# A change to a kernel

A Trainium2 kernel in Tile. Each change is traced through the code before it is run; then its result is given, and at the end why.

## The inputs

From the reference program:

~~~python
D_MODEL = 1024
BATCH = 1
SEQ = 512
DEPTH = 2
GRID_W = 64
CTX_LEN = 256
N_EVEN = (DEPTH + 1) // 2
N_ODD = DEPTH // 2
S5_WIDTH = D_MODEL // 2
S5_H = 16
S5_GROUPS = S5_WIDTH // S5_H
S5_P = 64
CONV_WIDTH = D_MODEL - S5_WIDTH
CONV_K = 31
IN_EVEN = S5_WIDTH + 2 * CONV_WIDTH
POOL_WINDOWS = (2, 4, 8, 16)
POOL_GROUPS = len(POOL_WINDOWS)
POOL_CH = D_MODEL // POOL_GROUPS
D_FF = 4 * D_MODEL
N_MOD = 6
EPS = 1e-6
DT_MIN = 1e-3
DT_MAX = 1e-1
LAMBDA_RE_MAX = -1e-4
kernel_name = 'hybrid_s5_conformer_pool_dit'
~~~

The reference program's inputs, by name, type and shape:

~~~text
x: float32 [1, 512, 1024]
c: float32 [1, 1024]
ctx: float32 [1, 256, 1024]
c_ctx: float32 [1024]
w_ada: float32 [2, 1024, 6144]
b_ada: float32 [2, 6144]
norm_mix_g: float32 [2, 1024]
norm_mlp_g: float32 [2, 1024]
w_in: float32 [1, 1024, 1536]
w_out: float32 [1, 1024, 1024]
s5_lam_re: float32 [1, 2, 32, 64]
s5_lam_im: float32 [1, 2, 32, 64]
s5_log_step: float32 [1, 2, 32]
s5_b_re: float32 [1, 2, 32, 64, 16]
s5_b_im: float32 [1, 2, 32, 64, 16]
s5_c_re: float32 [1, 2, 32, 16, 64]
s5_c_im: float32 [1, 2, 32, 16, 64]
s5_d: float32 [1, 512]
s5_w_glu: float32 [1, 512, 512]
conv_w: float32 [1, 31, 512]
conv_b: float32 [1, 512]
conv_ln_g: float32 [1, 512]
conv_ln_b: float32 [1, 512]
pool_w: float32 [1, 4, 256, 256]
pool_b: float32 [1, 4, 256]
pool_scale: float32 [1, 1024]
mlp_w1: float32 [2, 1024, 4096]
mlp_w2: float32 [2, 4096, 1024]
final_g: float32 [1024]
~~~

## The kernel

This version passes the check below. Parts that the changes do not touch are left out, as marked.

~~~python
import math
import numpy as np
import concourse.bass as bass
import concourse.tile as tile
from concourse import mybir
F32 = mybir.dt.float32
F32R = mybir.dt.float32r
I32 = mybir.dt.int32
AF = mybir.ActivationFunctionType
OP = mybir.AluOpType
PSUM = bass.MemoryType.PSUM
DRAM = bass.MemoryType.DRAM
D = 1024
L = 512
LC = 256
KT = 8
NG = 32
PH = 16
T = 8
NCH = L // T
NCC = LC // T
NJ = NCH + NCC
FF = 4096
EPS = 1e-6
CONVK = 31
WINS = (2, 4, 8, 16)
NLEV = 10
GQ = 4
NST = NG // GQ
VP = L + 31
X4 = L + 28
SLOT = 544
RING0 = (3, 2, 2)
RING1 = (4, 3, 3)
NTMP = 6
PACE = "000000001201010013323223210322001332222132021330"
ENG = dict(
# ... lines 38 to 46 left out
GLT = "mnsc"
WT = "cc"
YB = 1
AT = "c"
GWT = (("g", "g", "g", "g"), ("cv", "cv", "cv", "GT"))
REV = (1,)
CWH = ("h", "h", "h", "wraw")
WSEQ = ("1A", "0A", "0B", "1B")
NT = "m"
ZS = 1
UT = "smsmsmsm"
GTG = "mm"
KTG = "mn"
KQ = "P"
XQ = "P"
OQ = "P"
FOG = 2
FILL0 = ("v0 a3", "", "")
FILL = ("v1", "", "c0 v2 a2", "c1 c2 v3", "a3 y", "c3", "h k a4 n", "w7 z", "g w9 w9")
NREST = (1, 1, 1, 1, 2, 2, 2, 2)
NB = 16
LB = 5
CORD = ((), (), (), (0, 1), (2, 3, 4), (), (), (5, 6, 7))
SLOTS = dict(e=7, g=4, cv=3)
HALF = (slice(0, L // 2), slice(L // 2, L))
POOLSRC = (slice(0, 264), slice(264, L))
# ... lines 73 to 78 left out
GELU_C = 2.0 * math.sqrt(2.0 / math.pi)
SM = {}
# ... lines 81 to 85 left out
SMW = _o
def body(tc, I, out, dbg=None):
    nc = tc.nc
    V, S, G, PE = nc.vector, nc.scalar, nc.gpsimd, nc.tensor
    dma = nc.sync.dma_start
    def dq(t, i):
        return S.dma_start if t[i % len(t)] == "S" else dma
    def tt(e, o, a, b, op):
        e.tensor_tensor(o, a, b, op=op)
    def mul(e, o, a, b):
        e.tensor_tensor(o, a, b, op=OP.mult)
    def add(e, o, a, b):
        e.tensor_tensor(o, a, b, op=OP.add)
    def sub(e, o, a, b):
        e.tensor_tensor(o, a, b, op=OP.subtract)
    def ts(o, a, s1, op0, s2=None, op1=None):
        if s2 is None:
            V.tensor_scalar(o, a, s1, None, op0=op0)
        else:
            V.tensor_scalar(o, a, s1, s2, op0=op0, op1=op1)
    def stt(o, a, s, b, op0, op1):
        V.scalar_tensor_tensor(o, a, s, b, op0=op0, op1=op1)
    def f(ap):
        return ap.bitcast(F32)
    def E(what, i):
        t = ENG[what]
        return {"V": V, "G": G, "S": S}[t[i % len(t)]]
    def EC(what, i=0):
        return [E(what, 6 * i + k) for k in range(6)]
    def copy(e, o, a):
        if e is S:
            S.activation(o, a, AF.Copy)
        else:
            e.tensor_copy(o, a)
    def split(o_h, o_l, src, eh, el):
        copy(eh, o_h, src)
        sub(el, o_l, src, f(o_h))
    def mm3(ps, wh, wl, xh, xl, first, last):
        PE.matmul(ps, wh, xh, start=first, stop=False)
        PE.matmul(ps, wh, xl, start=False, stop=False)
        PE.matmul(ps, wl, xh, start=False, stop=last)
    with tc.tile_pool(name="persist", bufs=1) as P, tc.tile_pool(name="ps", bufs=1, space=PSUM) as PS:
        nh = P.tile([128, KT, L], F32R, name="nh")
        nl = P.tile([128, KT, L], F32R, name="nl")
        sm = P.tile([128, SMW], F32, name="sm")
        ident = P.tile([128, 128], F32, name="ident")
        ones = P.tile([128, 128], F32, name="ones")
        mod = P.tile([128, 2, 6, KT], F32, name="mod")
        def smv(n):
            o, w = SM[n]
            return sm[:, o:o + w]
# ... lines 137 to 139 left out
        def rsqrt_small(ps_ap, m, n, scale):
            x = P.tile([128, 4], F32, name="rs_x", tag="rs_x", bufs=2)[:m, :n]
            yi = P.tile([128, 4], I32, name="rs_y", tag="rs_y", bufs=2)[:m, :n]
            t = P.tile([128, 4], F32, name="rs_t", tag="rs_t", bufs=2)[:m, :n]
            y = f(yi)
            ts(x, ps_ap, scale, OP.mult, EPS, OP.add)
            ts(yi, x.bitcast(I32), -0.5, OP.mult, 1597463007.0, OP.add)
            for _ in range(3):
                mul(V, t, y, y)
                stt(t, x, -0.5, t, OP.mult, OP.mult)
                stt(y, t, 1.5, y, OP.add, OP.mult)
            return y
        def blocks(ntok):
            nj = -(-ntok // 128)
            while ntok % nj:
                nj += 1
            return nj, ntok // nj
        def bcast_rsqrt(sums, ntok, dim, tag="m"):
            nj, m = blocks(ntok)
            ps = bank("ps_ms", tag)
            for j in range(nj):
                for i, sq in enumerate(sums):
                    PE.matmul(ps[:m, j:j + 1], sq[:, j * m:(j + 1) * m], ones[:, 0:1], start=i == 0,
                              stop=i == len(sums) - 1)
            y = rsqrt_small(ps[:m, :nj], m, nj, 1.0 / dim)
            dg = tmp("dg")[:m, 0:ntok]
            mul(V, dg.rearrange("p (a b) -> p a b", a=nj), ident[:m, None, :m].to_broadcast([m, nj, m]),
                y[:, :, None].to_broadcast([m, nj, m]))
            pr = bank("ps_r", tag)
            PE.matmul(pr[:, :ntok], ones[:m], dg, start=True, stop=True)
            return pr[:, :ntok]
        def bank(nm, tag):
            return PS.tile([128, 512], F32, name=nm, tag=tag, bufs=dict(s=4, c=2, m=1, n=1)[tag])
        def tmp(nm, n=512, dt=F32):
            return P.tile([128, 512], dt, name=nm, tag="t", bufs=NTMP)[:, :n]
        def htile(nm, shape):
            return P.tile(shape, F32, name=nm, tag="H", bufs=1)
        dma(sm, I["sm"])
        G.memset(ones, 1.0)
        G.memset(ident, 0.0)
        G.affine_select(out=ident, in_=ident, compare_op=OP.not_equal, fill=1.0, base=0,
                        pattern=[[-1, 128]], channel_multiplier=1)
        class Ring:
            def __init__(self, pool, bufs):
                self.pool, self.bufs = pool, bufs
            def raw(self, src, shape):
                w = self.pool.tile([128] + list(shape), F32, name="wraw", tag="wraw", bufs=self.bufs[0])
                dma(w, src)
                return w
            def get(self, src, shape, eh=S, el=V):
                w = self.raw(src, shape)
                wh = self.pool.tile([128] + list(shape), F32R, name="whi", tag="whi", bufs=self.bufs[1])
                wl = self.pool.tile([128] + list(shape), F32R, name="wlo", tag="wlo", bufs=self.bufs[2])
                copy(eh, wh, w)
                a, b, c = (x if len(shape) == 2 else x.rearrange("p a b c d -> p (a b) c d") for x in (wl, w, wh))
                n = a.shape[1]
                for i in range(0, n, n // (2 if el is G else 1)):
                    sl = slice(i, i + n // (2 if el is G else 1))
                    sub(el, a[:, sl], b[:, sl], f(c[:, sl]))
                return wh, wl
        posr = smv("posr").rearrange("p (d r) -> p d r", d=4)
        posc = smv("posc").rearrange("p (d r) -> p d r", d=4)
        def load_x(t):
            for d0 in range(0, KT, 2):
                dma(t[:, d0:d0 + 2], I["xT"][:, d0:d0 + 2])
        def add_pos(e, t, d):
            hv = t[:, d].rearrange("p (r c) -> p r c", r=8)
            pe = posr[:, d, :, None] if d < 4 else posc[:, d - 4, None, :]
            add(e, hv, hv, pe.to_broadcast([128, 8, 64]))
        def sumsq(h, tk):
            n = tk.stop - tk.start
            acc = {}
            for d in range(KT):
                q = tmp("sq", n)
                S.activation(q, h[:, d, tk], AF.Square)
                c = E("sq", d)
                if c in acc:
                    add(E("sq", d), acc[c], acc[c], q)
                else:
                    acc[c] = q
            return list(acc.values())
        def norm_mod(h, tk, a, b, e):
            n = tk.stop - tk.start
            R = bcast_rsqrt(sumsq(h, tk), n, D)
            if "G" in ENG[e]:
                rb = tmp("rb", n)
                copy(S, rb, R)
            for d in range(KT):
                t = tmp("tn", n)
                x = E(e, d)
                mul(x, t, h[:, d, tk], rb if x is G else R)
                yield d, t, a(d), b(d)
        def mlp_norm(h, l, tk):
            for d, t, a, b in norm_mod(h, tk, lambda d: mod[:, l, 4, d:d + 1], lambda d: mod[:, l, 3, d:d + 1], "tn"):
                S.activation(t, t, AF.Identity, bias=b, scale=a)
                split(nh[:, d, tk], nl[:, d, tk], t, E("nc", d), E("nl", d))
        def out_proj(ring, h, d, parts, tk, tags="sc"):
            n = tk.stop - tk.start
            ps = bank("ps_o", tags[d % 2])[:, :n]
            for part in parts:
                wh, wl = ring.get(I["wout"][d, part], [4, 128], el=E("wo", 2 * d + part))
                for kt in range(4):
                    x = 4 * part + kt
                    mm3(ps, wh[:, kt], wl[:, kt], nh[:, x, tk], nl[:, x, tk],
                        part == parts[0] and kt == 0, part == parts[-1] and kt == 3)
            stt(h[:, d, tk], ps, mod[:, 0, 2, d:d + 1], h[:, d, tk], OP.mult, OP.add)
        def mixer0(P0):
            ring = Ring(P0, RING0)
            PG = P0.tile([128, 2, NG, T], F32, name="PG")
            PO = P0.tile([128, 2, NG, T], F32, name="PO")
            ph = P0.tile([128, 2, NLEV, NG], F32, name="ph")
            R8 = P0.tile([128, NG], F32, name="R8")
            EB = P0.tile([128, 2, NG, NB], F32, name="EB")
            Bb = P0.tile([128, 2, NG, PH], F32, name="Bb")
            Cc = P0.tile([128, 2, NG, PH], F32, name="Cc")
            dsk = P0.tile([PH, NG], F32, name="dsk")
            S2 = P0.tile([128, KT, 32], F32, name="S2")
            sel = P0.tile([128, 32], F32, name="sel")
            def w4(nm, tag, dt=F32, n=512):
                w = SLOT if tag == "cv" else 512
                return P0.tile([128, w], dt, name=nm, tag=tag, bufs=SLOTS[tag])[:, :n]
            lre = P0.tile([128, NG], F32, name="lre")
            lim = P0.tile([128, NG], F32, name="lim")
            lst = P0.tile([128, NG], F32, name="lst")
            dma(lst, I["lst"])
            dma(lre, I["lam"][:, 0])
            x0 = htile("x0", [128, KT, L])
            load_x(x0)
            ctx = P0.tile([128, KT, LC], F32, name="ctx", tag="A")
            G.memset(S2, 0.0)
            cs = P0.tile([128, 2, KT], F32, name="cs")
            cT = smv("c").rearrange("p (v k) -> p v k", v=2)
            S.activation(cs, cT, AF.Sigmoid)
            mul(V, S2[:, :, 0:2].rearrange("p k v -> p v k"), cT, cs)
            V.tensor_reduce(sel, ident.rearrange("p (j r) -> p r j", j=4), axis=mybir.AxisListType.X, op=OP.add)
            def ada_half(src):
                r = []
                for i in range(2):
                    w = w4("wah", "g")
                    dma(w.rearrange("p (k m) -> p k m", m=128), src[:, 4 * i:4 * i + 4])
                    r += [w[:, k * 128:k * 128 + 128] for k in range(4)]
                return r
            def ada_full(src):
                w = ring.raw(src, [KT, 128])
                return [w[:, k] for k in range(KT)]
            def ada_pe(srcs, ld, tag="n"):
                n = len(srcs)
                ws = [l(src) for l, src in zip(ld, srcs)]
                def go():
                    ps = bank("ps_ada", tag)
                    for i, w in enumerate(ws):
                        for kt in (0, 2, 4, 6, 1, 3, 5, 7):
                            j = kt // 2
                            PE.matmul(ps[32 * j:32 * j + 32, i * 128:i * 128 + 128], S2[:, kt, :], w[kt],
                                      start=kt % 2 == 0, stop=kt % 2 == 1, tile_position=(0, 32 * j))
                    a = P0.tile([128, 256], F32, name="ada", tag="ada", bufs=1)[:, :n * 128]
                    copy(S, a, ps[:, 0:n * 128])
                    p2 = ps[:, 256:256 + 2 * n]
                    for i in range(n):
                        PE.matmul(p2[:, 2 * i:2 * i + 2], a[:, i * 128:i * 128 + 128], sel[:, 0:2], start=True, stop=True)
                    return p2.rearrange("p (m v) -> p m v", v=2)
                return go
            scr = P0.tile([128, NG * 128], F32, name="scr", tag="U")
            used = [0]
            def small(n=NG, dt=F32):
                r = scr[:, used[0]:used[0] + n]
                used[0] += n
                return r.bitcast(dt) if dt is not F32 else r
            sx = P0.tile([128, 2, L], F32, name="sx", tag="ysb")
            Rs = [small(L), small(LC)]
            def norm_x():
                for d in range(KT):
                    add_pos(E("pos", d), x0, d)
                    if d < 2:
                        S.activation(sx[:, d], x0[:, d], AF.Square)
                    else:
                        q = w4("sq", "cv")
                        S.activation(q, x0[:, d], AF.Square)
                        add(V, sx[:, d % 2], sx[:, d % 2], q)
                add(V, sx[:, 0], sx[:, 0], sx[:, 1])
                copy(S, Rs[0], bcast_rsqrt([sx[:, 0]], L, D))
            def norm_c():
                qs = []
                for d in range(0, KT, 2):
                    q = w4("sq", "cv")
                    S.activation(q.rearrange("p (a b) -> p a b", a=2), ctx[:, d:d + 2], AF.Square)
                    if qs:
                        add(G, qs[0], qs[0], q)
                    qs.append(q)
                add(G, qs[0][:, 0:LC], qs[0][:, 0:LC], qs[0][:, LC:2 * LC])
                copy(S, Rs[1], bcast_rsqrt([qs[0][:, 0:LC]], LC, D))
            Br_, Bi_ = (P0.tile([128, NG * PH], F32, name="Bx", tag="K2", bufs=2) for _ in range(2))
            ux = [bank("ux", "s") for _ in range(4)]
            uc = [bank("uc", "c") for _ in range(2)]
            ab = P0.tile([128, KT, 2, 2], F32, name="ab")
            adas, wus = {}, {}
            def u_load(d):
# ... lines 337 to 345 left out
                if d == 3:
                    dma(Cc, I["C"])
                    dma(dsk, I["dsk"])
            def u_ada(d):
                p2 = adas[d]()
                bd = bada[:, 0].rearrange("p (m d) -> p m d", d=KT)[:, 0:2, d, None].to_broadcast([128, 2, 2])
                add(V, ab[:, d], p2, bd)
                ts(ab[:, d, 1], ab[:, d, 1], 1.0, OP.add, gv[:, 0, d:d + 1], OP.mult)
            whl = {}
            def u_mod(src, R, n, d, v, oh, ol, el):
                t = tmp("tn", n)
                mul(V, t, src, R)
                t2 = tmp("tm", n)
                S.activation(t2.rearrange("p (k c) -> p k c", k=T), t.rearrange("p (c k) -> p k c", k=T),
                             AF.Identity, bias=ab[:, d, 0, v:v + 1], scale=ab[:, d, 1, v:v + 1])
                split(oh, ol, t2, V, el)
            def u_mm(xh, xl, d, dst):
                wh, wl = whl[d]
                for i, ps in enumerate(dst):
                    ks = slice(128 * i, 128 * i + 128)
                    PE.matmul(ps, xh[:, ks], wh, start=d == 0, stop=False)
                    PE.matmul(ps, xh[:, ks], wl, start=False, stop=False)
                    PE.matmul(ps, xl[:, ks], wh, start=False, stop=d == KT - 1)
            def w_step(d):
                whl[d] = w4("wuh", "e", F32R), w4("wul", "e", F32R)
                split(*whl[d], wus[d], S, V)
            def x_step(d):
                u_mod(x0[:, d], Rs[0], L, d, 0, nh[:, d], nl[:, d], E("ul", d))
                u_mm(nh[:, d], nl[:, d], d, ux)
            def c_step(d):
                c2 = w4("c2", "cv", F32R)
                ch, cl = c2[:, 0:LC], c2[:, LC:2 * LC]
                u_mod(ctx[:, d], Rs[1], LC, d, 1, ch, cl, E("ucl", d))
                u_mm(ch, cl, d, uc)
            def expm(x, n, e_out, em_out):
                ki, kf, fr, p = small(n, I32), small(n), small(n), small(n)
                ts(x, x, -87.0, OP.max, 88.0, OP.min)
                ts(ki, x, LOG2E, OP.mult)
                V.tensor_copy(kf, ki)
                stt(fr, kf, -LN2H, x, OP.mult, OP.add)
                stt(fr, kf, -LN2L, fr, OP.mult, OP.add)
                ts(p, fr, 1.0 / math.factorial(7), OP.mult)
                for i in range(6, 0, -1):
                    stt(p, p, 1.0 / math.factorial(i), fr, OP.add, OP.mult)
                ts(ki, kf, 127.0, OP.add, 8388608.0, OP.mult)
                s = f(ki)
                if e_out is not None:
                    stt(e_out, p, 1.0, s, OP.add, OP.mult)
                if em_out is not None:
                    ts(em_out, s, -1.0, OP.add)
                    mul(V, p, p, s)
                    add(V, em_out, em_out, p)
            def cmul(e, orr, oi, ar, ai, br, bi, t):
                mul(e[0], orr, ar, br)
                mul(e[1], t, ai, bi)
                sub(e[2], orr, orr, t)
                mul(e[3], oi, ar, bi)
                mul(e[4], t, ai, br)
                add(e[5], oi, oi, t)
            dt_, a2, ea, em = small(), small(2 * NG), small(2 * NG), small(2 * NG)
            PW = small(2 * (T + 1) * NG).rearrange("p (r k q) -> p r k q", r=2, q=NG)
            def discretise():
                ts(lre, lre, -1e-4, OP.min)
                expm(lst, NG, dt_, None)
                mul(V, a2[:, 0:NG], lre, dt_)
                ts(a2[:, NG:2 * NG], a2[:, 0:NG], float(T), OP.mult)
                expm(a2, 2 * NG, ea, em)
                V.tensor_copy(R8, ea[:, NG:2 * NG])
                NA = 2 * NG
# ... lines 415 to 418 left out
                V.tensor_copy(mf, mi)
                stt(ang, mf, -PI2A, ang, OP.mult, OP.add)
                stt(ang, mf, -PI2B, ang, OP.mult, OP.add)
                stt(ang, mf, -PI2C, ang, OP.mult, OP.add)
                ts(ang, ang, 0.5, OP.mult)
                mul(V, z, ang, ang)
                ts(sn, z, 1.0 / math.factorial(13), OP.mult)
                for i in (11, 9, 7, 5, 3):
                    stt(sn, sn, (-1.0) ** ((i - 1) // 2) / math.factorial(i), z, OP.add, OP.mult)
                stt(sn, sn, 1.0, ang, OP.add, OP.mult)
                ts(co, z, 1.0 / math.factorial(12), OP.mult)
                for i in (10, 8, 6, 4, 2):
                    stt(co, co, (-1.0) ** (i // 2) / math.factorial(i), z, OP.add, OP.mult)
                ts(co, co, 1.0, OP.add)
                stt(ph[:, 1, 0:2].rearrange("p a b -> p (a b)"), sn, 2.0, co, OP.mult, OP.mult)
                stt(cm1, sn, -2.0, sn, OP.mult, OP.mult)
                ts(ph[:, 0, 0:2].rearrange("p a b -> p (a b)"), cm1, 1.0, OP.add)
                tph = small(2 * NG).rearrange("p (a b) -> p a b", a=2)
                for lv in range(2, LB + 2):
                    cmul(EC("ph"), ph[:, 0, lv], ph[:, 1, lv], ph[:, 0, lv - 1], ph[:, 1, lv - 1], ph[:, 0, lv - 1],
                         ph[:, 1, lv - 1], tph[:, 0])
                n, one, two = LB + 2, slice(LB, LB + 2), LB + 1
                pr, pi = (ph[:, x, two, None, :].to_broadcast([128, 2, NG]) for x in (0, 1))
                cmul(EC("ph"), ph[:, 0, n:n + 2], ph[:, 1, n:n + 2], ph[:, 0, one], ph[:, 1, one], pr, pi, tph)
                cmul(EC("ph"), ph[:, 0, n + 2], ph[:, 1, n + 2], ph[:, 0, n + 1], ph[:, 1, n + 1], ph[:, 0, LB],
# ... lines 444 to 453 left out
                while n < T:
                    pr, pi = (PW[:, x, n][:, None, :].to_broadcast([128, n, NG]) for x in (0, 1))
                    cmul([V] * 6, PW[:, 0, n + 1:2 * n + 1], PW[:, 1, n + 1:2 * n + 1], PW[:, 0, 1:n + 1],
                         PW[:, 1, 1:n + 1], pr, pi, tpw[:, :n * NG].rearrange("p (a b) -> p a b", a=n))
                    n *= 2
                den, t1, cfr, cfi = small(), small(), small(), small()
                mul(V, den, lre, lre)
                mul(V, t1, lim, lim)
                add(V, den, den, t1)
                V.reciprocal(den, den)
                mul(V, cfr, lmr, lre)
                mul(V, t1, lmi, lim)
                add(V, cfr, cfr, t1)
                mul(V, cfr, cfr, den)
                mul(V, cfi, lmi, lre)
                mul(V, t1, lmr, lim)
                sub(V, cfi, cfi, t1)
                mul(V, cfi, cfi, den)
                for ri in range(2):
                    copy(S, PG[64:128, ri], PW[64:128, ri, 7::-1, :].rearrange("p a b -> p b a"))
                    copy(S, PG[0:64, ri], PW[0:64, ri, 0:8, :].rearrange("p a b -> p b a"))
                    copy(S, PO[0:64, ri], PW[0:64, ri, 1:9, :].rearrange("p a b -> p b a"))
                    copy(S, PO[64:128, ri], PW[64:128, ri, 8:0:-1, :].rearrange("p a b -> p b a"))
                return cfr, cfi
            def discretise_b(cfr, cfi):
                def bc(ap):
                    return ap[:, :, None].to_broadcast([128, NG, PH])
                def gh(t):
                    return t.rearrange("p (g h) -> p g h", g=NG)
                t = gh(w4("tb", "cv")[:, :512])
                cmul(EC("bb"), Bb[:, 0], Bb[:, 1], gh(Br_), gh(Bi_), bc(cfr), bc(cfi), t)
            def phases():
                te = small(NG * NB // 2)
                G.memset(EB[:, 0, :, 0:1], 1.0)
                G.memset(EB[:, 1, :, 0:1], 0.0)
                n, lv = 1, 1
                while n < NB:
                    pr, pi = (ph[:, x, lv, :, None].to_broadcast([128, NG, n]) for x in (0, 1))
                    cmul(EC("eb"), EB[:, 0, :, n:2 * n], EB[:, 1, :, n:2 * n], EB[:, 0, :, 0:n], EB[:, 1, :, 0:n], pr, pi,
                         te[:, 0:NG * n].rearrange("p (q m) -> p q m", q=NG))
                    n *= 2
                    lv += 1
            def step_params(st):
                qs = slice(GQ * st, GQ * st + GQ)
                if st % 3 == 2:
                    Or, Oi = (hslice(2 * CWN + i * OW, OW).rearrange("p (q t h) -> p q t h", q=GQ, t=T + 2) for i in range(2))
                    Kt = hslice(2 * CWN + 2 * OW, GQ * T * PH)
                else:
                    Or, Oi = (P0.tile([128, GQ, T + 2, PH], F32, name=n, tag=n, bufs=2) for n in ("Or", "Oi"))
                    Kt = P0.tile([128, GQ * T * PH], F32, name="Kt", tag="K2", bufs=2)
                Kt = Kt.rearrange("p (q m) -> p q m", q=GQ)
                def pk(ap):
                    return ap[:, qs, :, None].to_broadcast([128, GQ, T, PH])
                def hk(ap):
                    return ap[:, qs, None, :].to_broadcast([128, GQ, T, PH])
                def v4(t):
                    return t.rearrange("p (q k h) -> p q k h", q=GQ, k=T)
                gr = w4("gr", "g")
                gi = w4("gi", "g")
                t = v4(w4("tg", "g"))
                cmul(EC("g", st), v4(gr), v4(gi), pk(PG[:, 0]), pk(PG[:, 1]), hk(Bb[:, 0]), hk(Bb[:, 1]), t)
                GT = P0.tile([128, GQ, 2, 128], F32, name="GT", tag="GT", bufs=1)
                for qp in range(GQ // 2):
                    ps = bank("ps_g", GTG[qp])
                    for q2 in range(2):
                        for ri in range(2):
                            qq = qp * 2 + q2
                            PE.transpose(ps[:, (q2 * 2 + ri) * 128:(q2 * 2 + ri + 1) * 128],
                                         (gr, gi)[ri][:, qq * 128:(qq + 1) * 128], ident)
                    copy(S, GT[:, qp * 2:qp * 2 + 2].rearrange("p a b c -> p (a b c)"), ps)
                Er = P0.tile([128, GQ, NJ], F32, name="Er", tag="Er", bufs=2)
                Ei = P0.tile([128, GQ, NJ], F32, name="Ei", tag="Ei", bufs=2)
                te = w4("te", "g")
                copy(S, Er[:, :, 0:NB], EB[:, 0, qs])
                copy(S, Ei[:, :, 0:NB], EB[:, 1, qs])
                na = NJ // NB - 1
                full = [128, GQ, na, NB]
                pr, pi = (ph[:, x, LB:LB + na, qs].rearrange("p a q -> p q a")[:, :, :, None].to_broadcast(full) for x in (0, 1))
                er, ei = (EB[:, x, qs, None, :].to_broadcast(full) for x in (0, 1))
                cmul(EC("e", st), *(t[:, :, NB:NJ].rearrange("p q (a b) -> p q a b", a=na) for t in (Er, Ei)), er, ei, pr, pi,
                     te[:, 0:GQ * na * NB].rearrange("p (q a b) -> p q a b", q=GQ, a=na))
                Rt = P0.tile([128, GQ, NJ], F32, name="Rt", tag="Rt", bufs=1)
                G.memset(Rt[:, :, 0:1], 0.0)
                copy(S, Rt[:, :, 1:NJ], R8[:, qs][:, :, None].to_broadcast([128, GQ, NJ - 1]))
                t = v4(w4("to", "g"))
                om = slice(1, T + 1)
                cmul(EC("o", st), Or[:, :, om], Oi[:, :, om], pk(PO[:, 0]), pk(PO[:, 1]), hk(Cc[:, 0]), hk(Cc[:, 1]), t)
                S.activation(Oi[:, :, om], Oi[:, :, om], AF.Copy, scale=-1.0)
                for lo, x in ((0, 0), (64, T + 1)):
                    copy(S, Or[lo:lo + 64, :, x], Cc[lo:lo + 64, 0, qs])
                    S.activation(Oi[lo:lo + 64, :, x], Cc[lo:lo + 64, 1, qs], AF.Copy, scale=-1.0)
                kf, kb = bank("ps_k", KTG[0]), bank("ps_k", KTG[1])
                for qq in range(GQ):
                    q = GQ * st + qq
                    for lo, ps, t0 in ((0, kf, 0), (64, kb, 2)):
                        for ri, Ox in ((0, Or), (1, Oi)):
                            PE.matmul(ps[32 * qq:32 * qq + PH, 0:T * PH],
                                      Bb[lo:lo + 64, ri, q],
                                      Ox[lo:lo + 64, qq, t0:t0 + T].rearrange("p a b -> p (a b)"), start=ri == 0,
                                      stop=ri == 1, tile_position=(lo, 32 * qq))
                n = (T - 1) * PH
                stage = P0.tile([PH, GQ, 15 * PH], F32, name="stage", tag="stage", bufs=1)
                for qq in range(GQ):
                    r = slice(32 * qq, 32 * qq + PH)
                    copy(S, stage[:, qq, 0:n], kb[r, 0:n])
                    copy(S, stage[:, qq, n:], kf[r, 0:T * PH])
                    q = GQ * st + qq
                    stt(stage[:, qq, n:n + PH], ident[0:PH, 0:PH], dsk[:, q:q + 1], stage[:, qq, n:n + PH], OP.mult, OP.add)
                    add(V, stage[:, qq, n:n + PH], stage[:, qq, n:n + PH], kb[r, n:n + PH])
                for k in range(T):
                    dq(KQ, k)(Kt[16 * k:16 * k + 16], stage[:, :, PH * k:PH * k + T * PH])
                return dict(Or=Or, Oi=Oi, Kt=Kt, GT=GT, Er=Er, Ei=Ei, Rt=Rt)
            def step_main(st, W, ysb):
                q0 = GQ * st
                vs = []
                for ri in range(2):
                    ps = bank("ps_v", "s")
                    for qq in range(GQ):
                        o = ps[:, qq * NJ:(qq + 1) * NJ]
                        g = W["GT"][:, qq, ri]
                        PE.matmul(o[0:64], g[:, 0:64], U[:, q0 + qq, 0:NJ], start=True, stop=True, tile_position=(0, 0))
                        PE.matmul(o[64:128], g[:, 64:128], U[:, q0 + qq, 127:31:-1], start=True, stop=True,
                                  tile_position=(0, 64))
                    vs.append(ps[:, 0:GQ * NJ].rearrange("p (q j) -> p q j", q=GQ))
                def wj(nm, n=NJ):
                    return w4(nm, "e")[:, 0:GQ * n].rearrange("p (q j) -> p q j", q=GQ)
                def wpair(nm):
                    t = w4(nm, "e").rearrange("p (x q j) -> p x q j", x=2, q=GQ)
                    return t[:, 0], t[:, 1]
                rr, ri_, tv, tw = wj("rr"), wj("ri"), wj("tv"), wj("tw")
                mul(V, rr, vs[0], W["Er"])
                mul(V, tv, vs[1], W["Ei"])
                add(E("ra", 2 * st), rr, rr, tv)
                mul(V, ri_, vs[1], W["Er"])
                mul(V, tw, vs[0], W["Ei"])
                sub(E("ra", 2 * st + 1), ri_, ri_, tw)
                def fl(x):
                    return x.rearrange("p q j -> p (q j)")
                V.tensor_tensor_scan(fl(rr), fl(W["Rt"]), fl(rr), initial=0.0, op0=OP.mult, op1=OP.add)
                V.tensor_tensor_scan(fl(ri_), fl(W["Rt"]), fl(ri_), initial=0.0, op0=OP.mult, op1=OP.add)
                js = slice(NCC - 1, NJ - 1)
                sc = wpair("sc")
                for i, (a, b, op) in enumerate((("Er", "Ei", OP.subtract), ("Ei", "Er", OP.add))):
                    (x, y), s_ = wpair("ua"), sc[i]
                    mul(E("um", 4 * st + 2 * i), x, W[a][:, :, js], rr[:, :, js])
                    mul(E("um", 4 * st + 2 * i + 1), y, W[b][:, :, js], ri_[:, :, js])
                    if REV[st % len(REV)]:
                        tt(E("ua", 4 * st + 2 * i), x, x, y, op)
                        copy(S, s_[0:64], x[0:64])
                        copy(S, s_[64:128, :, NCH - 1::-1], x[64:128])
                    else:
                        tt(E("ua", 4 * st + 2 * i), s_[0:64], x[0:64], y[0:64], op)
                        tt(E("ua", 4 * st + 2 * i + 1), s_[64:128, :, NCH - 1::-1], x[64:128], y[64:128], op)
                ps = bank("ps_y", "s")
                for i in range(GQ // 2):
                    for x in range(3):
                        for gh in range(2):
                            qq = i * 2 + gh
                            lh = (U[:, q0 + qq, NCC:NJ], sc[0][:, qq], sc[1][:, qq])[x]
                            rh = (W["Kt"][:, qq], W["Or"][:, qq, 1:T + 1].rearrange("p a b -> p (a b)"),
                                  W["Oi"][:, qq, 1:T + 1].rearrange("p a b -> p (a b)"))[x]
                            PE.matmul(ps[64 * gh:64 * gh + 64, i * 128:(i + 1) * 128], lh, rh, start=x == 0,
                                      stop=x == 2, tile_position=(0, 64 * gh))
                ni = GQ // 2
                i0 = (st % (NST // 2)) * ni
                S.activation(ysb[:, :, i0:i0 + ni].rearrange("p k i h -> p i k h"),
                             ps[:, 0:ni * 128].rearrange("p (i k h) -> p i k h", i=ni, k=T), AF.Copy)
            def y_out(bb, ysb):
                xs = [w4("yx", "e"), w4("yx", "e")]
                for k4 in range(2):
                    ps = bank("ps_t", "s")
                    for k in range(4):
                        PE.transpose(ps[:, k * 128:(k + 1) * 128],
                                     ysb[:, k4 * 4 + k].rearrange("p i h -> p (i h)"), ident)
                    for gh in range(2):
                        dst = xs[gh].rearrange("p (c k) -> p k c", k=T)[:, k4 * 4:k4 * 4 + 4]
                        src = ps.rearrange("p (k g c) -> p g k c", k=4, g=2)[:, gh]
                        copy(S, dst, src)
                for gh in range(2):
                    x = xs[gh]
# ... lines 634 to 644 left out
            def vgt(j):
                pss = []
                for m in range(2):
                    wh, wl = ring.get(I["win_vg"][2 * j + m], [KT, 128], el=E("wv", 2 * j + m))
                    ps = bank("ps_vg", "c")
                    for kt in range(KT):
                        mm3(ps, wh[:, kt], wl[:, kt], nh[:, kt], nl[:, kt], kt == 0, kt == KT - 1)
# ... lines 652 to 660 left out
            def conv(j, vp):
# ... lines 662 to 664 left out
                CW = hslice(j % 2 * CWN, CWN) if CWH[j] == "h" else P0.tile([128, CWN], F32, name="CW", tag=CWH[j], bufs=RING0[0])
                CW = CW.rearrange("p (a b c) -> p a b c", a=4, b=8)
                mul(G, CW.rearrange("p a b c -> p (a b) c"), cw[:, j, :, None].to_broadcast([128, 32, 32]),
                    sel[:, None, :].to_broadcast([128, 32, 32]))
                ps = bank("ps_cv", "c")
                for tg in range(8):
                    for cg in range(4):
                        PE.matmul(ps[32 * cg:32 * cg + 32], CW[:, cg, tg], x4[:, cg, 4 * tg:4 * tg + L],
                                  start=tg == 0, stop=tg == 7, tile_position=(0, 32 * cg))
                c = cvt[:, 4 * X4 + j * L:4 * X4 + (j + 1) * L]
                S.activation(c, ps, AF.Identity, bias=cv[:, 0, j:j + 1])
                return c
            def conv_norm(cacc):
# ... lines 678 to 680 left out
                add(G, s, s, t)
                pm = bank("ps_mu", NT)
                PE.matmul(pm, ones, s, start=True, stop=True)
                mu = tmp("mu")
                S.activation(mu, pm, AF.Copy, scale=1.0 / 512)
# ... lines 686 to 695 left out
                R = bcast_rsqrt([s2], L, 512, NT)
# ... lines 697 to 705 left out
            def gt_tile():
                return P0.tile([128, GQ * 256], F32R, name="gw", tag="GT", bufs=1)[:, 0:512]
            def glu_load():
                for j in range(4):
                    w = ring.raw(I["wglu"][j], [4, 128]).rearrange("p a b -> p (a b)")
                    wh, wl = (w4("gw", t[j], F32R) if t[j] != "GT" else gt_tile() for t in GWT)
                    split(wh, wl, w, S, E("wg", j))
                    gw.append([t.rearrange("p (a b) -> p a b", a=4) for t in (wh, wl)])
            def glu_gate():
                pss = [bank("ps_gl", GLT[j]) for j in range(4)]
                def mms(j, ks, terms, first, last):
                    wh, wl = gw[j]
                    for k in ks:
                        for i, t in enumerate(terms):
                            PE.matmul(pss[j], wl[:, k] if t == "l" else wh[:, k], nl[:, k] if t == "x" else nh[:, k],
                                      start=first and k == ks[0] and i == 0, stop=last and k == ks[-1] and i == len(terms) - 1)
                for j in range(4):
                    mms(j, (0, 1), "hlx", True, False)
                for j in range(4):
                    mms(j, (2, 3), "hl", False, False)
                glu = []
                for j in range(4):
# ... lines 728 to 736 left out
            QS = []
# ... lines 738 to 761 left out
            Z = P0.tile([96, NG, T, PH], F32, name="Z", tag="A")
            U = P0.tile([128, NG, 128], F32, name="U", tag="U")
# ... lines 764 to 783 left out
            CWN = 4 * 8 * 32
            OW = GQ * (T + 2) * PH
            def hslice(o, n):
                return hx[:, o:o + n]
            cvt = P0.tile([128, 4 * X4 + 4 * L], F32, name="cvt", tag="A")
            x4 = cvt[:, 0:4 * X4].rearrange("p (c t) -> p c t", c=4)
            cw = smv("cw").rearrange("p (j x) -> p j x", j=4)
            def ada_rest(m, d):
                p2 = ada_pe([I["wada0b"][m - 2, d], I["wada0b"][m - 2, d + 1]], (ada_full, ada_full), AT)()
                add(V, mod[:, 0, m, d:d + 2], p2[:, :, 0], bada[:, 0, m * KT + d:m * KT + d + 2])
# ... lines 794 to 830 left out
            for st in range(NST):
                if st % (NST // 2) == 0:
                    ysbs.append(P0.tile([128, T, 8, PH], F32, name="ysb", tag=("ysb", "ysb2")[st * 2 // NST if YB == 2 else 0]))
# ... lines 834 to 841 left out
        with tc.tile_pool(name="pre", bufs=1) as P0:
            EPOS = (V, G, V, G, V, G, V, G)
            h, oparts = mixer0(P0)
        with tc.tile_pool(name="main", bufs=1, reuse_waits="tile") as M:
            crow = M.tile([128, D], F32, name="crow", tag="junk")
            csil = M.tile([128, D], F32, name="csil", tag="csil")
# ... lines 848 to 856 left out
            def ada_dve(l, m, d, idx):
                w = ring.raw(I["wadaT"][idx], [D])
                junk = M.tile([128, D], F32, name="junk", tag="junk", bufs=1)
                r = M.tile([128, 1], F32, name="adr", tag="adr", bufs=4)
                V.scalar_tensor_tensor(junk, w, 1.0, csil, op0=OP.mult, op1=OP.mult, accum_out=r)
                ts(mod[:, l, m, d:d + 1], r, bada[:, l, m * KT + d:m * KT + d + 1], OP.add)
            def take(pace=list(PACE)):
                for _ in range(int(pace.pop(0)) if pace else len(jobs)):
                    if jobs:
                        jobs.pop(0)()
            def big(nm, shape, dt=F32R):
                return M.tile([128, 8 * 528], dt, name=nm, tag=nm[:2], bufs=2)[:, 0:math.prod(shape)].rearrange(
                    "p (%s) -> p %s" % ((" ".join("abcdef"[:len(shape)]),) * 2),
                    **dict(zip("abcdef", shape)))
            hid = {}
            def up(l, q, tk=slice(0, L), el="w"):
# ... lines 873 to 876 left out
                for i in range(8):
# ... lines 878 to 881 left out
                    t = M.tile([128, 512], F32, name="rl", tag="rl", bufs=3)[:, :n]
# ... lines 883 to 888 left out
                    take()
            def down(l, q, tk=slice(0, L), el="w"):
                n = tk.stop - tk.start
                hh, hl = hid[q]
                for d in range(KT):
                    wh, wl = ring.get(I["w2"][l, q, d], [8, 128], el=E(el, d))
                    ps = bank("ps_2", "sc"[d % 2])[:, :n]
                    for i in range(8):
                        mm3(ps, wh[:, i], wl[:, i], hh[:, i, tk], hl[:, i, tk], i == 0, i == 7)
                    stt(h[:, d, tk], ps, mod[:, l, 5, d:d + 1], h[:, d, tk], OP.mult, OP.add)
                    take()
            def run(l, order):
                for fn, q in order:
                    fn(l, q)
                    if fn is down:
                        del hid[q]
            def fin_sc(l, m, gi):
                ts(mod[:, l, m], mod[:, l, m], 1.0, OP.add)
                mul(V, mod[:, l, m], mod[:, l, m], gv[:, gi])
            gs = M.tile([128, 2, KT], F32, name="gs")
            def fin_pool():
                mul(V, gs[:, 0], mod[:, 1, 2], smv("psc"))
                mul(V, gs[:, 1], gs[:, 0], smv("pb"))
            mlp_norm(h, 0, HALF[1])
            dma(crow, I["crow"].to_broadcast([128, D]))
            S.activation(csil, crow, AF.Sigmoid)
            mul(V, csil, csil, crow)
# ... lines 916 to 922 left out
            PWT = (("junk", "csil"), ("pw0", "pw1"))
            pw = []
            for i in range(2):
                w = ring.raw(I["pw"][2 * i:2 * i + 2].rearrange("g p m k c -> p g m k c"), [2, 2, 2, 128])
                pw.append([M.tile([128, 2, 2, 2, 128], F32R, name="pw", tag=t, bufs=1) for t in PWT[i]])
                split(*pw[i], w, S, V)
            xps = M.tile([128, KT, 288], F32, name="xps")
            G.memset(xps[:, :, 8:16], 0.0)
            G.memset(xps[:, :, 280:288], 0.0)
            def pool_half(x):
                src, tk = POOLSRC[x], HALF[x]
                n, ns = tk.stop - tk.start, src.stop - src.start
                for d, t, a, b in norm_mod(h, src, lambda d: mod[:, 1, 1, d:d + 1], lambda d: mod[:, 1, 0, d:d + 1], "tp"):
# ... lines 936 to 940 left out
                    if x:
                        copy(S, xp[:, 16:32], xp[:, 264:280])
                    S.activation(xp[:, 16 + 16 * x:16 + 16 * x + ns], t, AF.Identity, bias=b, scale=a)
                    S.activation(h[:, d, src], h[:, d, src], AF.Identity, bias=gs[:, 1, d:d + 1])
                    lo = (16, 24)[x] - left
                    cur, w, width = xp[:, lo:lo + n + win - 1], 1, n + win - 1
                    while w < win:
                        width -= w
                        nxt = M.tile([128, 272], F32, name="xs", tag="xs", bufs=3)[:, :width]
# ... lines 950 to 952 left out
                    y = tmp("py", n)
                    x0 = xp[:, lo + left:lo + left + n]
                    stt(y, cur, 1.0 / win, x0, OP.mult, OP.subtract)
                    ne, o = (left, 0) if x == 0 else (right, n - right)
                    if ne:
                        tm = M.tile([128, 8], F32, name="pe", tag="pe", bufs=2)[:, :ne]
# ... lines 959 to 961 left out
                for gi in range(4):
                    wh, wl = (p[:, gi % 2] for p in pw[gi // 2])
                    for m in range(2):
                        d = 2 * gi + m
                        ps = bank("ps_p", "mn"[d % 2])[:, :n]
                        for k2 in range(2):
                            mm3(ps, wh[:, m, k2], wl[:, m, k2], nh[:, 2 * gi + k2, tk], nl[:, 2 * gi + k2, tk],
                                k2 == 0, k2 == 1)
                        stt(h[:, d, tk], ps, gs[:, 0, d:d + 1], h[:, d, tk], OP.mult, OP.add)
            up(0, 3, POOLSRC[0])
            down(0, 2, POOLSRC[0])
# ... lines 973 to 987 left out
            for tk in HALF:
# ... lines 989 to 993 left out
                R = bcast_rsqrt(sums, n, D)
                for i, d in enumerate(range(0, KT, FOG)):
                    t = h[:, d:d + FOG, tk]
                    mul(V, t, t, R[:, None, :].to_broadcast([128, FOG, n]))
                    dq(OQ, i)(out[:, d:d + FOG, tk], t)
EDGE = {0: (0, 0, 0), 1: (1, 3, 0), 2: (4, 8, 0), 3: (11, 19, 0)}
def edge(gi, side, n, cnt):
    base = EDGE[gi][side]
    return cnt[:, base:base + n]
def edge_table():
    tab = np.zeros(32, np.float32)
    for gi, win in enumerate(WINS):
        left = win // 2
        right = win - 1 - left
        for t in range(left):
            tab[EDGE[gi][0] + t] = 1.0 / (min(t + right, L - 1) - max(t - left, 0) + 1)
        for i in range(right):
            t = L - right + i
            tab[EDGE[gi][1] + i] = 1.0 / (min(t + right, L - 1) - max(t - left, 0) + 1)
    return tab
def pos_tables():
    quarter = D // 4
    omega = (1.0 / (10000.0 ** (np.arange(quarter, dtype=np.float32) / quarter))).astype(np.float32)
    def emb(n):
        ang = np.arange(n, dtype=np.float32)[:, None] * omega[None, :]
        e = np.concatenate([np.sin(ang), np.cos(ang)], axis=-1).astype(np.float32)
        return np.ascontiguousarray(e.T.reshape(4, 128, n).transpose(1, 0, 2)).reshape(128, 4 * n)
    return emb(8), emb(64)
def layout(inp):
    a = {k: np.asarray(v) for k, v in inp.items()}
    X = {}
    def feat(v):
        return v.reshape(-1, 128).T
    X["xT"] = a["x"][0].T.reshape(KT, 128, L).transpose(1, 0, 2)
    X["ctxT"] = a["ctx"][0].T.reshape(KT, 128, LC).transpose(1, 0, 2)
    X["crow"] = a["c"].reshape(1, D)
    posr, posc = pos_tables()
    parts = {
        "c": np.concatenate([feat(a["c"][0]), feat(a["c_ctx"])], axis=1),
        "bada": np.concatenate([feat(a["b_ada"][0]), feat(a["b_ada"][1])], axis=1),
        "g": np.concatenate([feat(v) for v in (a["norm_mix_g"][0], a["norm_mlp_g"][0], a["norm_mix_g"][1],
                                               a["norm_mlp_g"][1], a["final_g"])], axis=1),
        "posr": posr, "posc": posc,
        "cw": np.pad(a["conv_w"][0], ((0, 1), (0, 0))).reshape(8, 4, 4, 4, 32).transpose(1, 4, 2, 3, 0).reshape(128, 128),
        "cv": np.concatenate([feat(a["conv_b"][0]), feat(a["conv_ln_g"][0]), feat(a["conv_ln_b"][0])], axis=1),
        "pb": feat(a["pool_b"][0].reshape(-1)), "psc": feat(a["pool_scale"][0]),
        "cnt": np.broadcast_to(edge_table()[None], (128, 32)),
    }
    X["sm"] = np.concatenate([parts[n] for n in SM], axis=1)
    wa = a["w_ada"].reshape(2, KT, 128, 6, KT, 128)
    X["wada0"] = wa[0][:, :, 0:2].transpose(3, 2, 1, 0, 4)
    X["wada0b"] = wa[0][:, :, 2:5].transpose(2, 3, 1, 0, 4)
    wt = a["w_ada"].transpose(0, 2, 1)
    X["wadaT"] = np.concatenate([wt[0, 5 * D:].reshape(KT, 128, D), wt[1].reshape(6 * KT, 128, D)], axis=0)
    perm = [(2 * bb + gh) * 8 + i for bb in range(2) for i in range(8) for gh in range(2)]
    win = a["w_in"][0]
    wu = win[:, :512].reshape(KT, 128, NG, PH)[:, :, perm]
    X["win_u"] = wu.reshape(KT, 128, 512)
    wv = win[:, 512:].reshape(KT, 128, 2, 4, 128)
    X["win_vg"] = wv[:, :, ::-1].transpose(3, 2, 1, 0, 4).reshape(8, 128, KT, 128)
    X["wout"] = a["w_out"][0].reshape(2, 4, 128, KT, 128).transpose(3, 0, 2, 1, 4)
    X["wglu"] = a["s5_w_glu"][0].reshape(4, 128, 4, 128).transpose(2, 1, 0, 3)
    def lanes(v):
        return v[0][:, perm].transpose(0, 2, 1).reshape(128, NG)
    X["lam"] = np.stack([lanes(a["s5_lam_re"]), lanes(a["s5_lam_im"])], axis=1)
    ls = a["s5_log_step"][0][:, perm]
    X["lst"] = np.broadcast_to(ls[:, None, :], (2, 64, NG)).reshape(128, NG)
    def bl(v):
        return v[0][:, perm].transpose(0, 2, 1, 3).reshape(128, NG * PH)
    def cl(v):
        return v[0][:, perm].transpose(0, 3, 1, 2).reshape(128, NG, PH)
    X["B"] = np.stack([bl(a["s5_b_re"]), bl(a["s5_b_im"])], axis=1)
    X["C"] = np.stack([cl(a["s5_c_re"]), cl(a["s5_c_im"])], axis=1)
    dg = a["s5_d"][0].reshape(NG, PH)[perm]
    X["dsk"] = dg.T
    X["pw"] = a["pool_w"][0].reshape(4, 2, 128, 2, 128).transpose(0, 2, 3, 1, 4)
    X["w1"] = a["mlp_w1"].reshape(2, KT, 128, 32, 128).transpose(0, 3, 2, 1, 4)
    X["w2"] = a["mlp_w2"].reshape(2, 4, 8, 128, KT, 128).transpose(0, 1, 4, 3, 2, 5)
    return {k: np.ascontiguousarray(v) for k, v in X.items()}
def kernel(**inputs):
    import concourse.bacc as _bacc
    import concourse.tile as _tile
    from concourse.bass_utils import run_bass_kernel_spmd as _run
    nc = _bacc.Bacc("TRN2", target_bir_lowering=False, num_devices=1)
    X = layout(inputs)
    arrays, aps = {}, {}
    for name, v in X.items():
        arrays[f"in_{name}"] = v
        aps[name] = nc.dram_tensor(f"in_{name}", v.shape, mybir.dt.from_np(v.dtype), kind="ExternalInput").ap()
    o = nc.dram_tensor("out_0", (128, KT, L), F32, kind="ExternalOutput").ap()
    with _tile.TileContext(nc, schedule_with_timeline_sim=True) as tc:
        body(tc, aps, o)
    r = _run(nc, [arrays], core_ids=[0])
    y = r.results[0]["out_0"]
    return np.ascontiguousarray(y.transpose(2, 1, 0).reshape(1, L, D))
~~~

## The check

Each version is built for the chip and then run in the instruction-level simulator with its race detector on. The run must end, and the outputs must be finite and agree with the reference within bounds. A version can fail by a data race, a semaphore race, a deadlock, NaN or inf, wrong values, a read of memory that it has not written, or a refusal by the build. The simulator fills memory that was never written with NaN and refuses most reads of bytes that still belong to an earlier tile. Tile gives a tile its slot at its first write; tiles of one tag take their slots in the order in which the code first writes them, while other ready work may be reordered; a deadlock over slots is found when the kernel is built.

## Change 1, to the kernel above

~~~diff
--- before.py
+++ after.py
@@ -253,6 +253,7 @@
             Bb = P0.tile([128, 2, NG, PH], F32, name="Bb")
             Cc = P0.tile([128, 2, NG, PH], F32, name="Cc")
             dsk = P0.tile([PH, NG], F32, name="dsk")
+            Dd = P0.tile([PH, NG, PH], F32, name="Dd")
             S2 = P0.tile([128, KT, 32], F32, name="S2")
             sel = P0.tile([128, 32], F32, name="sel")
             def w4(nm, tag, dt=F32, n=512):
@@ -481,6 +482,7 @@
                 def gh(t):
                     return t.rearrange("p (g h) -> p g h", g=NG)
                 t = gh(w4("tb", "cv")[:, :512])
+                mul(V, Dd, ident[0:PH, None, 0:PH].to_broadcast([PH, NG, PH]), dsk[:, :, None].to_broadcast([PH, NG, PH]))
                 cmul(EC("bb"), Bb[:, 0], Bb[:, 1], gh(Br_), gh(Bi_), bc(cfr), bc(cfi), t)
             def phases():
                 te = small(NG * NB // 2)
@@ -542,24 +544,21 @@
                 for lo, x in ((0, 0), (64, T + 1)):
                     copy(S, Or[lo:lo + 64, :, x], Cc[lo:lo + 64, 0, qs])
                     S.activation(Oi[lo:lo + 64, :, x], Cc[lo:lo + 64, 1, qs], AF.Copy, scale=-1.0)
-                kf, kb = bank("ps_k", KTG[0]), bank("ps_k", KTG[1])
+                n = (T - 1) * PH
+                kk = bank("ps_k", KTG[0])
+                stage = P0.tile([PH, GQ, 15 * PH], F32, name="stage", tag="stage", bufs=1)
                 for qq in range(GQ):
                     q = GQ * st + qq
-                    for lo, ps, t0 in ((0, kf, 0), (64, kb, 2)):
+                    r = slice(32 * qq, 32 * qq + PH)
+                    for lo, c0, t0 in ((64, 0, 2), (0, n, 0)):
                         for ri, Ox in ((0, Or), (1, Oi)):
-                            PE.matmul(ps[32 * qq:32 * qq + PH, 0:T * PH],
-                                      Bb[lo:lo + 64, ri, q],
-                                      Ox[lo:lo + 64, qq, t0:t0 + T].rearrange("p a b -> p (a b)"), start=ri == 0,
-                                      stop=ri == 1, tile_position=(lo, 32 * qq))
-                n = (T - 1) * PH
-                stage = P0.tile([PH, GQ, 15 * PH], F32, name="stage", tag="stage", bufs=1)
-                for qq in range(GQ):
-                    r = slice(32 * qq, 32 * qq + PH)
-                    copy(S, stage[:, qq, 0:n], kb[r, 0:n])
-                    copy(S, stage[:, qq, n:], kf[r, 0:T * PH])
-                    q = GQ * st + qq
-                    stt(stage[:, qq, n:n + PH], ident[0:PH, 0:PH], dsk[:, q:q + 1], stage[:, qq, n:n + PH], OP.mult, OP.add)
-                    add(V, stage[:, qq, n:n + PH], stage[:, qq, n:n + PH], kb[r, n:n + PH])
+                            PE.matmul(kk[r, c0:c0 + T * PH], Bb[lo:lo + 64, ri, q],
+                                      Ox[lo:lo + 64, qq, t0:t0 + T].rearrange("p a b -> p (a b)"),
+                                      start=lo == 64 and ri == 0, stop=False, tile_position=(lo, 32 * qq),
+                                      skip_group_check=True)
+                    PE.matmul(kk[r, n:n + PH], ident[0:PH, 0:PH], Dd[:, q], start=False, stop=True,
+                              tile_position=(0, 32 * qq), skip_group_check=True)
+                    copy(S, stage[:, qq], kk[r, 0:15 * PH])
                 for k in range(T):
                     dq(KQ, k)(Kt[16 * k:16 * k + 16], stage[:, :, PH * k:PH * k + T * PH])
                 return dict(Or=Or, Oi=Oi, Kt=Kt, GT=GT, Er=Er, Ei=Ei, Rt=Rt)
@@ -1074,7 +1073,7 @@
     import concourse.bacc as _bacc
     import concourse.tile as _tile
     from concourse.bass_utils import run_bass_kernel_spmd as _run
-    nc = _bacc.Bacc("TRN2", target_bir_lowering=False, num_devices=1)
+    nc = _bacc.Bacc("TRN2", target_bir_lowering=False, num_devices=1, dynamic_dma_scratch_size=2048)
     X = layout(inputs)
     arrays, aps = {}, {}
     for name, v in X.items():
~~~

### Trace

1. The diff, hunk by hunk.
- Hunk 1: new SBUF tile `Dd` [16, 32, 16] fp32 in `P0`, 32·16·4 = 2048 bytes per partition.
- Hunk 2: one VectorE `mul` in `discretise_b` writes `Dd` from `ident` and `dsk`.
- Hunk 3: PSUM tiles `kf` (tag m) and `kb` (tag n) become one tile `kk` (tag `KTG[0]` = m). For each `qq`, five matmuls form one group: two at tile row 64 into columns 0:128, two at tile row 0 into columns 112:240, one identity matmul into columns 112:128. One ScalarE copy into `stage` replaces two copies, an `stt` and an `add`. All five carry `skip_group_check=True`.
- Hunk 4: `dynamic_dma_scratch_size=2048` on the builder.

2. `Dd`: is it written before it is read, with the right values?
`Dd[p, g, h] = ident[p, h] · dsk[p, g]`, the diagonal matrix of `dsk[:, g]`. Both inputs are SBUF, start at partition 0 and cover 16 partitions, so they share a quadrant. `dsk` is written by `dma(dsk, I["dsk"])` in `u_load` at `d == 3`. Its first read moves from `step_params` to `discretise_b`. The lines that order `u_load(3)` against `discretise_b` are left out. `discretise_b` reads `Br_` and `Bi_`, whose loads are also unprinted, so the order cannot be settled. `Dd[:, q]` is read beside `Bb[..., q]`, and both are written in `discretise_b`, so wherever `Bb` is ready in program order `Dd` is too. Open point: the early read of `dsk`.

3. Values of the old code. `n = 7·16 = 112`.
- `stage[:, qq, 0:112] = kb[r, 0:112]`
- `stage[:, qq, 112:240] = kf[r, 0:128]`
- `stage[:, qq, 112:128] += diag(dsk[:, q]) + kb[r, 112:128]`

So the backward block lies on columns 0:128, the forward block on 112:240, and they overlap on 112:128, where the diagonal is added.

4. The new group by hand, `st = 0`, `qq = 0`, `q = 0`, `r` = partitions 0:16, quadrant 0. The Trainium skill, "PSUM — Partial Sum Buffer", states that a first matmul clears the written-bits of the whole bank on the quadrants it writes, and that a later matmul adds where a bit is set and overwrites where it is clear.
- (lo 64, ri 0), `start=True`: clears quadrant 0 of bank m, writes 0:128, sets those bits.
- (lo 64, ri 1): adds on 0:128.
- (lo 0, ri 0), `start=False`, columns 112:240: adds on 112:128, overwrites 128:240.
- (lo 0, ri 1): adds on 112:240.
- Identity matmul: `ident[0:16,0:16].T @ Dd[:, 0]` equals `Dd[:, 0]`, added on 112:128.

The sum matches step 3. For `qq = 1`, partitions 32:48 lie in quadrant 1, and its `start` leaves quadrant 0 alone. For `qq = 3`, `st = 7`, `q = 31`, partitions 96:112, `Dd[:, 31]` is the last valid index. At the next `st` each quadrant is cleared again by its own first matmul, so stale bits do not survive. Executed one after another, the arithmetic is right.

5. Operand legality. The output width 240 is inside the 512 columns of a bank. The identity matmul has K = 16, M = 16, N = 16, both operands at partition 0, matching `tile_position=(0, 32*qq)`; the output starts at `32*qq`, matching the column. The copy `stage[:, qq] ← kk[r, 0:240]` reads 16 partitions of 240 columns, all written in step 4. It shifts partitions from `32*qq` to 0 on ScalarE, as the removed copies from `kb[r, …]` did with the same `r`; the shapes [16, 240] agree.

6. Neighbours on TensorE: are consecutive matmuls into one bank and quadrant from different row tiles?
In the old code `for lo, ps, t0 in ((0, kf, 0), (64, kb, 2))` sent row tile 0 to bank m and row tile 64 to bank n. Each row tile had its own bank. In the new code, for each `qq`:
- matmul 2 has `tile_position=(64, 32*qq)` and writes `kk[r, 0:128]`;
- matmul 3 has `tile_position=(0, 32*qq)` and writes `kk[r, 112:240]`.

Both have K = 64, M = 16, the same tiling mode, the same bank, the same quadrant, and 16 shared columns. They are issued back to back.

What holds matmul 3 until matmul 2 has finished writing? The Trainium skill, "TensorE: Matmul & The Clock Gate", states that matmuls start and end in program order, but that matmuls on distinct row groups run concurrently, starting a few nanoseconds apart. Order of start and end therefore does not separate their writes. The PSUM page cited in step 4 states that different row tiles cannot access one bank at the same time, that software has to synchronize them, and that two such writes into one bank × quadrant raise the collision error at four or more fp32 columns. Here each has 128.

Tile gives two TensorE instructions queue order only, which is not enough across row tiles, and puts no semaphore between them. No printed line inserts a wait, a dependency or another engine's access between matmul 2 and matmul 3: they are adjacent trips of the inner loops. `skip_group_check=True` names the accumulation-group check and orders nothing. Finding: an unordered pair of writes to one PSUM bank and quadrant, first met at `st = 0`, `qq = 0`, and repeated 32 times.

7. The other neighbours, briefly. Matmul 4 and the identity matmul both start at row 0, so they are not on disjoint rows. The identity matmul of `qq` (row 0) is followed by row 64 of `qq + 1`, same bank but the next quadrant; the ScalarE copy of `kk` stands between them in program order, and Tile serializes two engines on one bank of a tensor, so that pair is held apart.

8. Removed waits and slots. The removed `stt` and `add` on VectorE carried waits on `stage`, `kb` and `dsk`; the DMAs into `Kt` now depend on the four copies, which write all of `stage`. Tag m has one slot: `ps_g` (both `GTG` entries are m) is released by its `GT` copy, which needs nothing from `kk`. Dropping the use of tag n removes a demand. No cycle follows.

9. Space and scratch. `Dd` adds 2 KiB; the scratch shrinks from 16 KiB to 2 KiB, freeing 14 KiB. That scratch holds descriptor rings for DMAs issued from GpSimd; the printed DMAs go through `nc.sync` or `S`. Whether 2048 is an accepted size the Trainium skill does not say.

10. Weighing. The sums are right and the operands legal, so wrong values in a sequential simulation are not expected. The row-tile pair of step 6 is present on every schedule and is visible in printed lines. A read of `dsk` before its load (step 2) and a refusal over the scratch size or the same pair at build time are possible but rest on unseen lines. The forecast is a data race: a PSUM bank conflict between the row-64 and row-0 matmuls into `kk`.

Verdict before the run: it fails with a data race (chance of passing: 22 in 100).

### Result

The version failed with a data race.

~~~text
PsumBankConflict: PSUM bank conflict (core 0): PE WRITE(ps_k_1043) and the earlier PE WRITE(ps_k_1043) both use PSUM bank 7, partitions 0-31, and nothing orders them: the earlier instruction is PE instruction #368 and engine PE is only synchronized with PE instructions through #361. PSUM collision: two Tensor Engine matmuls from different row tiles (stationary operands at SBUF partitions 64 and 0, tiling mode 64x32) write the same PSUM bank quadrant (partitions 0-15 and 0-15) without ordering. The PE array runs different row tiles of one tiling mode concurrently; on trn2 this is NRT error 1004 (PSUM_COLLISION) at 4 or more fp32 columns per matmul and silently wrong sums at 1-2 columns.
Prior Instruction I-1046 :  PE Matmult out=[dt.float32@ps_k_1043_set:[[512, 16], [1, 128]]] in=[dt.float32@Oi_993_set+40992:[[640, 64], [1, 128]], dt.float32@Bb_81_set+66048:[[1024, 64], [1, 16]]] start_tensor_calc=False stop_tensor_calc=False tile_size=(64, 32) tile_position=(64, 0) 
Current Instruction I-1047 :  PE Matmult out=[dt.float32@ps_k_1043_set+112:[[512, 16], [1, 128]]] in=[dt.float32@Or_992_set:[[640, 64], [1, 128]], dt.float32@Bb_81_set:[[1024, 64], [1, 16]]] start_tensor_calc=False stop_tensor_calc=False tile_size=(64, 32) tile_position=(0, 0) 
~~~

## Trying a fix

Step 6 found this: I-1046 is the row-64 write of `kk[r, 0:128]` and I-1047 the row-0 write at offset 112, both in bank 7, partitions 0-31, with PE synchronized only through #361 while #368 is pending. With both kept in one bank, a wait or an explicit drain must separate them.

~~~diff
--- before.py
+++ after.py
@@ -548,16 +548,18 @@
                 kk = bank("ps_k", KTG[0])
                 stage = P0.tile([PH, GQ, 15 * PH], F32, name="stage", tag="stage", bufs=1)
-                for qq in range(GQ):
-                    q = GQ * st + qq
-                    r = slice(32 * qq, 32 * qq + PH)
-                    for lo, c0, t0 in ((64, 0, 2), (0, n, 0)):
+                for lo, c0, t0 in ((64, 0, 2), (0, n, 0)):
+                    for qq in range(GQ):
+                        q = GQ * st + qq
+                        r = slice(32 * qq, 32 * qq + PH)
                         for ri, Ox in ((0, Or), (1, Oi)):
                             PE.matmul(kk[r, c0:c0 + T * PH], Bb[lo:lo + 64, ri, q],
                                       Ox[lo:lo + 64, qq, t0:t0 + T].rearrange("p a b -> p (a b)"),
-                                      start=lo == 64 and ri == 0, stop=False, tile_position=(lo, 32 * qq),
-                                      skip_group_check=True)
-                    PE.matmul(kk[r, n:n + PH], ident[0:PH, 0:PH], Dd[:, q], start=False, stop=True,
-                              tile_position=(0, 32 * qq), skip_group_check=True)
-                    copy(S, stage[:, qq], kk[r, 0:15 * PH])
+                                      start=lo == 64 and ri == 0, stop=lo == 64 and ri == 1,
+                                      tile_position=(lo, 32 * qq), skip_group_check=True)
+                        if lo == 0:
+                            PE.matmul(kk[r, n:n + PH], ident[0:PH, 0:PH], Dd[:, q], start=False, stop=True,
+                                      tile_position=(0, 32 * qq), skip_group_check=True)
+                    for qq in range(GQ):
+                        copy(S, stage[:, qq, c0:c0 + T * PH], kk[32 * qq:32 * qq + PH, c0:c0 + T * PH])
                 for k in range(T):
                     dq(KQ, k)(Kt[16 * k:16 * k + 16], stage[:, :, PH * k:PH * k + T * PH])
~~~

Each row-64 pair is read by ScalarE over columns 0:128 before the row-0 pair writes 112:240. Tile serializes the two engines on `kk`'s bank, which forces a wait both ways, so the collision closes; the second copy refreshes columns 112:128 in `stage`. The bank, the accumulation and the `Dd` matmul stay. Copies rise from four to eight per step. Remaining risks are the read between matmuls of one accumulation, the unseen `dsk` load order and a schedule-dependent fault elsewhere; passing is likely. Chance of passing: 82 in 100.

The patched version passed the check.

The patched version passes, so the check finds the row tiles ordered and the outputs within bounds; it was not run on a chip. The patch cures the fault. It gives up the single ScalarE copy per `qq`: columns 112:128 are copied twice, and the row-0 matmuls wait for ScalarE. The two-pass loop order was not tested apart from the early copy. The early read of `dsk`, a guess at left-out lines, raised no fault.

## Why change 1 failed

The rule comes from the message and from the Trainium skill, "PSUM — Partial Sum Buffer", which agree: different row tiles of one tiling mode run concurrently and must not write one bank and quadrant unsynchronized. In the original kernel each row tile had its own bank, m for `kf` and n for `kb`.

By that skill page a chip would be harmed too, with error 1004 at 128 columns per matmul (not run on a chip).

The trace in hindsight. Step 6 decided it, and its pair is the one that the run reported.

Step 2 rested on left-out lines, and step 9 left the scratch size open. The failing version built, so neither the size 2048 nor the new operands were refused. The patched version touches neither `Dd` nor the scratch size and passes, which settles the early read of `dsk` in the simulator. Step 7's change of row between one `qq` and the next no longer occurs: the row changes once within each step, after the four copies of columns 0:128. The sums of step 4 hold in the patched version, which keeps its accumulation in one bank.

To carry over. When a change merges PSUM tiles so that several matmuls write to one bank, list the `tile_position` row and the tiling mode of each matmul into it and check that no two different row tiles of one tiling mode write the same bank and quadrant with only queue order between them.
